# A change to a kernel

A Trainium2 kernel in raw Bass. Each change is traced through the code before it is run; then its result is given, and at the end why.

## The inputs

From the reference program:

~~~python
D_MODEL = 1024
BATCH = 1
SEQ = 512
DEPTH = 2
GRID_W = 64
CTX_LEN = 256
HEAD_DIM = 64
MIX_WIDTH = D_MODEL
ATT_WIDTH = MIX_WIDTH // 2
RET_WIDTH = MIX_WIDTH // 4
FOURIER_WIDTH = MIX_WIDTH - ATT_WIDTH - RET_WIDTH
ATT_Q_HEADS = ATT_WIDTH // HEAD_DIM
ATT_KV_HEADS = ATT_Q_HEADS // 4
ATT_GROUP = ATT_Q_HEADS // ATT_KV_HEADS
KV_WIDTH = ATT_KV_HEADS * HEAD_DIM
WINDOW = 128
BLOCK = 128
RET_HEADS = RET_WIDTH // HEAD_DIM
RET_CHUNK = 128
FOURIER_GROUPS = 4
FOURIER_DIM = FOURIER_WIDTH // FOURIER_GROUPS
PROJ_SIZES = (ATT_WIDTH, KV_WIDTH, KV_WIDTH, RET_WIDTH, RET_WIDTH, RET_WIDTH, RET_WIDTH, RET_WIDTH, FOURIER_WIDTH)
PROJ_WIDTH = ATT_WIDTH + 2 * KV_WIDTH + 5 * RET_WIDTH + FOURIER_WIDTH
D_FF = 4 * D_MODEL
N_MOD = 6
ROPE_BASE = 10000.0
EPS = 1e-6
NEG_INF = -1e30
kernel_name = 'hybrid_parallel_heads_dit_block'
_drawn_inputs = setup_inputs
def setup_inputs(seed: int = 0) -> dict:
    key = jax.random.key(seed)
    ks = jax.random.split(key, 20)
    f32 = jnp.float32
    def nrm(k, shape, scale):
        return jax.random.normal(k, shape, f32) * scale
    base_logit = jnp.asarray(np.log(2.0 ** (5 + np.arange(RET_HEADS)) - 1.0), f32)
    return {
        'x': nrm(ks[0], (BATCH, SEQ, D_MODEL), 1.0),
        'c': nrm(ks[1], (BATCH, D_MODEL), 1.0),
        'ctx': nrm(ks[2], (BATCH, CTX_LEN, D_MODEL), 1.0),
        'c_ctx': nrm(ks[3], (D_MODEL,), 1.0),
        'w_mod': nrm(ks[4], (DEPTH, D_MODEL, N_MOD * D_MODEL), 0.5 * D_MODEL ** -0.5),
        'b_mod': nrm(ks[5], (DEPTH, N_MOD * D_MODEL), 0.01),
        'norm1_g': 1.0 + nrm(ks[6], (DEPTH, D_MODEL), 0.01),
        'norm2_g': 1.0 + nrm(ks[7], (DEPTH, D_MODEL), 0.01),
        'w_in': nrm(ks[8], (DEPTH, D_MODEL, PROJ_WIDTH), D_MODEL ** -0.5),
        'w_out': nrm(ks[9], (DEPTH, MIX_WIDTH, D_MODEL), MIX_WIDTH ** -0.5),
        'q_norm_g': 1.0 + nrm(ks[10], (DEPTH, HEAD_DIM), 0.01),
        'k_norm_g': 1.0 + nrm(ks[11], (DEPTH, HEAD_DIM), 0.01),
        'attn_sink': nrm(ks[12], (DEPTH, ATT_Q_HEADS), 0.5),
        'ret_decay_logit': base_logit[None, None, :] + nrm(ks[13], (DEPTH, 2, RET_HEADS), 0.1),
        'ret_gn_g': 1.0 + nrm(ks[14], (DEPTH, RET_WIDTH), 0.01),
        'fourier_w': nrm(ks[15], (DEPTH, FOURIER_GROUPS, FOURIER_DIM, FOURIER_DIM), FOURIER_DIM ** -0.5),
        'w_ff1': nrm(ks[16], (DEPTH, D_MODEL, D_FF), D_MODEL ** -0.5),
        'w_ff2': nrm(ks[17], (DEPTH, D_FF, D_MODEL), D_FF ** -0.5),
    }
def setup_inputs(seed=0):
    import zlib
    import numpy as np
    out = dict(_drawn_inputs(seed))
    spreads = {}
    factors = {'norm1_g': 8.0,
     'norm2_g': 8.0,
     'q_norm_g': 8.0,
     'k_norm_g': 8.0,
     'attn_sink': 8.0,
     'ret_gn_g': 8.0}
    for name, (base, spread) in spreads.items():
        noise = np.random.default_rng([zlib.crc32(name.encode()), seed]).standard_normal(out[name].shape)
        drawn = base * np.exp(spread * noise) if base else spread * noise
        out[name] = jnp.asarray(drawn.astype(out[name].dtype))
    for name, factor in factors.items():
        out[name] = (out[name] * factor).astype(out[name].dtype)
    return out
~~~

## The kernel

This version passes the check below. Parts that the changes do not touch are left out, as marked.

~~~python
import concourse.bass as bass
from concourse import mybir
from contextlib import ExitStack
P = 128
D, DEPTH, LAT, CTX = 1024, 2, 512, 256
KT = D // P
NT, NL = (LAT + CTX) // P, LAT // P
COLS = LAT + CTX
HD = 64
FL, FC = LAT // 2 + 1, CTX // 2 + 1
GROUPS = [(0, 512), (512, 512), (1024, 512), (1536, 512), (2048, 256)]
DFF = 4096
# ... lines 13 to 39 left out
def build(nc, a):
# ... lines 41 to 57 left out
    (Xin, rows, maskf, modst), (Zc,), (Pb, PTs, AO, klk, modat, matt, kh), (Hhi, Hlo, tmpt), (Shi, Slo), (Pq, Pk, Pr, Pg, Pu) = overlay(
        [("Xin", [P, NT, D], fp32), ("rows", [P, 2, P], fp32), ("maskf", [P, 2, P], fp32),
         ("modst", [P, NST, UE], fp32)],
        [("Zc", [P, 2, 2, CTX], fp32)],
        [("Pb", [P, 2, 640], fp32), ("PTs", [P, 2, 640], fp32), ("AO", [P, 512], fp32), ("klk", [P, NT, 512], f32r),
         ("modat", [P, NSA, UE], fp32), ("matt", [P, 2, 2, MCH], fp32), ("kh", [P, 2, COLS], f32r)],
# ... lines 64 to 68 left out
    (Tb, Ab, sqb, _, macc), (outs,), (_, _, scr), (qT, kT, rqT, rkT) = overlay(
# ... lines 70 to 73 left out
        [("qT", [P, 4, COLS], fp32), ("kT", [P, COLS], fp32), ("rqT", [P, 2, COLS], fp32), ("rkT", [P, 2, COLS], fp32)])
# ... lines 75 to 96 left out
    gs = sb("gs", [P, DEPTH, 2, KT, 2])
# ... lines 98 to 123 left out
    psA, psB, psS = pb("psA", 1024), pb("psB", 1024), pb("psS", 1024)
    pair = [psA, psB]
    ps6, ps7 = pb("ps6", 512), pb("ps7", 512)
# ... lines 127 to 133 stand in the diff
        act pool_init mask_ready""".split()
    S = {n: stack.enter_context(nc.semaphore(n)) for n in names}
    raw_in = [stack.enter_context(nc.semaphore(f"raw_in{i}")) for i in range(3)]
# ... lines 137 to 144 left out
    TT = [NT, NL]
    CW = [COLS, LAT]
    LATENT, CONTEXT, BOTH = (0, LAT), (LAT, COLS), (0, COLS)
    NORMS = [(0, 0, BOTH), (0, 1, LATENT), (0, 1, CONTEXT), (1, 0, LATENT), (1, 0, CONTEXT), (1, 1, LATENT)]
# ... lines 149 to 158 left out
    MOD0 = 16
    MOD1 = 53
    DFT_FIRST = [28, 101]
# ... lines 162 to 165 left out
    def columns_of(span):
        return [(c0, c1, s) for c0, c1, s in ((LAT, COLS, 1), (0, LAT, 0)) if span[0] <= c0 and c1 <= span[1]]
# ... lines 168 to 203 left out
    def mod_loads(w):
        return (w - MOD0) // 2 + 1 - ((4 if w % 2 else 5) if w >= LATE else 0)
    def dft_home(l, k):
        return dft3[:, :] if k == 2 else modraw[:, (DFT_FIRST[l] + k % 3) % 2, :]
    def dft_wait(engine, l, k):
        w = DFT_FIRST[l] + k % 3
# ... lines 210 to 282 left out
    def _(sp):
# ... lines 284 to 287 left out
        def m_load(w, slot, dst, src):
            if not isinstance(w, int) or w > MOD0 + 1:
                sp.wait_ge(S["mod_used"], w - 1 - MOD0)
# ... lines 291 to 297 left out
        def proj_src(l, u):
            g, part = u // 4, u % 4
            c0, n = GROUPS[g]
# ... lines 301 to 322 left out
        def first_mod(i):
            if i >= NST:
                engine, n, _ = FIRST[i - NST]
                sp.wait_ge(S["mod_first" if engine == "DVE" else "mod_pe"], n + 1)
            w = FIRST[i][2]
            sp.dma_start(modst[:, i % NST, :].rearrange("p (k n) -> p k n", k=2), mod_src(0, w // 4, w % 4)).then_inc(modst_in[i % NST], 16)
# ... lines 329 to 349 left out
        def amid(i):
            if i == 0:
                sp.wait_ge(S["g_cent"], NT)
            if i >= NSA:
                sp.wait_ge(S["mod_used"], MID + i - NSA + 1 - MOD0)
# ... lines 355 to 358 left out
        for l in range(DEPTH):
# ... lines 360 to 372 left out
            if l:
                sp.wait_ge(S["mod_used"], DFT_FIRST[0] + 3 - MOD0)
            sp.dma_start(dft3[:, :], a["dft_lat"][2]).then_inc(S["dft_in"], 16)
            for k in range(3, NL + (l == 0)):
                sp.wait_ge(S["mod_used"], w + k - 3 + 1 - MOD0)
                src = a["dft_lat"][k] if k < NL else a["dft_ctx"]
                sp.dma_start(dft_home(l, k)[:, 0:2 * FL if k < NL else 4 * FC], src).then_inc(mod_in[(w + k % 3) % 2], 16)
            for u in range(2, UO):
                if l and u == 3:
                    sp.wait_ge(S["sc_ready"], NT + NL)
# ... lines 383 to 440 left out
    def _(pool):
# ... lines 442 to 467 left out
        def norm(n):
            c0, c1 = NORMS[n][2]
            for j in range(1, KT, 2):
                pool.wait_ge(S["a_hi"], 8 * n + j + 1)
                nc.gpsimd.tensor_tensor(Alo[:, j, c0:c1], norm_at(j)[:, c0:c1], Ahi[:, j, c0:c1], ALU.subtract).then_inc(S["a_lo_odd"], 1)
        def mid(i):
            src, acc, part, wd, w = modat[:, i % NSA, :], matt[:, i // 4], i % 4, 20 + i, MID + i - MOD0
            pool.wait_ge(modat_in[i % NSA], 16 * (i // NSA + 1))
            if i:
                pool.wait_ge(S["mod_used"], w)
# ... lines 478 to 488 left out
            nc.gpsimd.tensor_tensor(acc, acc, macc[:, :, :], ALU.add).then_inc(S["mod_used"], 1)
        def low_stash(i):
            if i == 0:
                pool.wait_ge(S["mod_used"], MID + 8 - MOD0)
# ... lines 493 to 498 left out
        for l in range(DEPTH):
            if l == 0:
                low_parts(2, 10)
                pool.wait_ge(S["late_in"], 64)
                for i in range(8):
                    low_part(10 + i)
                    if i:
                        pool.wait_ge(S["rq_ready" if i <= 4 else "rk_ready"], i if i <= 4 else i - 4)
# ... lines 507 to 513 left out
            for j in range(NT - 1):
                for d in range(2):
                    t = WALK[d][j]
                    e = 2 * j + d
                    if t < NL:
                        pool.wait_ge(S["rk_ready"], l * NL + t + 1)
# ... lines 520 to 523 left out
            def decayed_queries(t):
                if t >= 2:
                    pool.wait_ge(S["ret_ready"], l * NT + t - 1)
                for d in range(2):
                    nc.gpsimd.tensor_tensor(xq_at(t).rearrange("p (d q n) -> p d q n", d=2, q=2)[:, d], rqT[:, :, t * P:(t + 1) * P],
                                            XQ[:, d, :, :], ALU.mult).then_inc(S["xq_ready"], 1)
            pool.wait_ge(S["tr_evac"], Q_TR[l])
# ... lines 531 to 537 left out
            pool.wait_ge(S["tr_evac"], TR_FIRST[l] + len(trs[l]))
            nc.gpsimd.memset(klk[:, :, 256:512].bitcast(fp32), 0.0).then_inc(S["kl_zero"], 1)
            pool.wait_ge(S["kl_zero"], l + 1)
            for g in range(2):
# ... lines 542 to 544 left out
                q = slice(64 * g, 64 * g + 64)
# ... lines 546 to 560 left out
            if l == 0:
                pool.wait_ge(S["sc_ready"], NT)
# ... lines 563 to 587 left out
    def _(act):
# ... lines 589 to 593 left out
        def hi_static(u):
            if u < UNITS:
                sem, value = unit_through(slot_before(u)) if u >= 2 else (None, 0)
                if u == TAIL0:
                    sem, value = "mod_used", MOD1 + 48 - MOD0
                hi(slot_of(u), raw_count(u) - 1, sem, value)
# ... lines 600 to 611 left out
        def stat_squares(n, m, ready, value):
            c0, c1 = NORMS[n][2]
            if m == KT - 1 and c0 == 0:
# ... lines 615 to 618 left out
            nc.scalar.activation(sqb[:, m % 2, c0:c1], X[:, m, c0:c1], ACT.Square).then_inc(S["stat_sq"], 1)
# ... lines 620 to 624 left out
        def norm_hi(n, k):
# ... lines 626 to 628 left out
            for dst in (Ahi[:, k, :], norm_at(k)) if k % 2 and n not in WIDE_LOW else (Ahi[:, k, :],):
                for c0, c1, s in columns_of(span):
                    last = nc.scalar.activation(dst[:, c0:c1], norm_at(k)[:, c0:c1], ACT.Identity, bias=sh[:, s:s + 1])
# ... lines 632 to 659 left out
        def x_copy(m):
            act.wait_ge(S["xT_ready"], m + 1)
            nc.scalar.activation(X[:, m, :], pair[m % 2][:, 0:COLS], ACT.Copy).then_inc(S["x_ready"], 1)
        def x_square(t):
            if t == 0:
                act.wait_ge(S["xa_in"], 16 * NT)
                act.wait_ge(S["xb_in"], 16 * NT)
            link(nc.scalar.activation(sq_junk, Xin[:, t, :], ACT.Square, accum_out=ssq[:, t, 0:1]))
        def row_copy(c):
            act.wait_ge(S["mod_pe"], 4 * c + 4)
# ... lines 670 to 690 stand in the diff
        norm_root(0)
        row_copy(1)
        for l in range(DEPTH):
            u0, uf = BASE[l], BASE[l] + UP + UO
# ... lines 695 to 700 stand in the diff
            for u in range(UP):
                last_of_group = (u % 4 == 3) if u < 16 else (u == 17)
                if last_of_group:
# ... lines 704 to 724 left out
                hi_static(u0 + u + 2)
# ... lines 726 to 734 left out
            if l == 0:
                act.wait_ge(S["rk_ready"], NL)
            for j, (kind, i) in enumerate(trs[l]):
                act.wait_ge(S["tr_ready"], TR_FIRST[l] + j + 1)
# ... lines 739 to 743 left out
                else:
                    dst, src = (rqT if kind == "rq" else rkT)[:, i, 0:CW[l]], src[:, 0:CW[l]]
                nc.scalar.activation(dst, src, ACT.Copy).then_inc(S["tr_evac"], 1)
            def key_hi(g):
                for half_ in range(2):
# ... lines 749 to 755 stand in the diff
            if l == 0:
                act.wait_ge(S["mod_used"], DFT_FIRST[0] + NL + 1 - MOD0)
                for s in range(2):
                    zc = psS[:, s * 512:(s + 1) * 512].rearrange("p (a b) -> p a b", a=2)
# ... lines 760 to 769 stand in the diff
            if l == 0:
                act.wait_ge(S["y_ready"], 1)
                nc.scalar.activation(Ahi[:, 6:8, LAT:COLS], psB[:, 0:512].rearrange("p (a b) -> p a b", a=2), ACT.Copy).then_inc(S["y_hi"], 1)
            query_hi(0)
            def y_high(c):
                act.wait_ge(S["y_ready"], 2 * l + 2 + c)
                nc.scalar.activation(Ahi[:, 6 + c, 0:LAT], psS[:, c * 512:c * 512 + 512], ACT.Copy).then_inc(S["y_hi"], 1)
# ... lines 777 to 789 left out
            def attention(s):
# ... lines 791 to 797 left out
                if s < n_items:
# ... lines 799 to 801 left out
                    q = b % 2
                    act.wait_ge(S["s_max"], it + 1)
                    if it >= 2:
# ... lines 805 to 812 stand in the diff
                if s >= 12 and (s - 12) % 8 == 0 and (s - 12) // 8 < TT[l]:
                    b = (s - 12) // 8
                    act.wait_ge(S["aoT_ready"], l * NT + b + 1)
# ... lines 816 to 826 left out
            def relu(f, hpar, p, k, value, span, at=0, later=False):
                c0, c1 = span
                act.wait_ge(S["lin_ready"], value)
                nc.scalar.activation(Tb[:, k % 2, c0:c1], pair[p][:, at + c0:at + c1], ACT.Relu).then_inc(S["relu_done"], 1)
                if not later:
                    hidden_hi(f, hpar, k, span)
            def hidden_hi(f, hpar, k, span):
                c0, c1 = span
                act.wait_ge(S["h_full"], f + 1)
                nc.scalar.activation(Hhi[:, hpar, k, c0:c1], Ab[:, k % 2, c0:c1], ACT.Copy).then_inc(S["h_hi"], 1)
            first, lin, hid = (0, CW[l]) if l else LATENT, LIN_FF[l], HID[l]
            if l == 0:
# ... lines 839 to 844 left out
                hi_static(uf)
                norm_root(1)
                stat_squares(2, 0, S["resid_done"], 9)
                hi_static(uf + 1)
# ... lines 849 to 856 left out
                hi_static(uf + 2)
                for j in range(KT):
                    norm_hi(2, j)
                    if j == 5:
                        hi_static(uf + 3)
            else:
                for u in range(UO):
                    if u < 7:
                        hi_static(u0 + UP + u + 2)
# ... lines 866 to 872 left out
                hi_static(uf + 1)
# ... lines 874 to 877 left out
            for k in range(4):
                if l == 0 and k > 1 or k == 3:
                    hi_static(uf + k + 2)
                relu(hid + k, 0, k % 2, k, lin + k + 1, first, LAT if l == 0 and k >= 2 else 0, l == 1 and k < 2)
                if l and k < 2:
                    hi_static(uf + k + 3)
# ... lines 884 to 887 left out
            def half(c, par):
                for k in range(8):
                    if isinstance(c, int):
                        hi_static(uf + 6 + 8 * c + k)
# ... lines 892 to 900 left out
            if l == 0:
                end = lin + 4 + 12 * (NCHUNK - 1)
                for k in range(4):
                    hi_static(uf + 62 + k)
                    relu(32 + k, 0, k % 2, k, end + k + 1, CONTEXT)
                for k in range(4):
                    hi_static(uf + 66 + k)
# ... lines 908 to 914 stand in the diff
                        stat_squares(4, m, S["resid_done"], RES_FF[0] + 64 + m + 1)
                    for k in ks:
                        norm_hi(3, k)
            else:
                for k in range(4):
                    hi_static(uf + 62 + k)
# ... lines 921 to 924 left out
    def _(dve):
        V = nc.vector
        counts = {"rq_ready": NL, "rk_ready": NL}
# ... lines 928 to 971 left out
        def gain(l, k, t0=0, t1=KT):
            g, n = parT[:, 16 * k + 8 * l + t0:16 * k + 8 * l + t1], 1 if l == DEPTH - 1 and k else 2
            link(V.scalar_tensor_tensor(out=gs[:, l, k, t0:t1, 0:n], in0=modT[:, l, 24 * k + 8 + t0:24 * k + 8 + t1, 0:n], scalar=1.0,
# ... lines 975 to 979 left out
        def norm_low(n, j):
            l, k, span = NORMS[n]
            dve.wait_ge(S["a_hi"], 8 * n + j + 1)
            for c0, c1, s in columns_of(span):
                last = V.scalar_tensor_tensor(out=Alo[:, j, c0:c1], in0=norm_at(j)[:, c0:c1], scalar=modT[:, l, 24 * k + j, s:s + 1],
                                              in1=Ahi[:, j, c0:c1], op0=ALU.add, op1=ALU.subtract)
            last.then_inc(S[a_lo_name(j)], 1)
        def norm_full(n, j, lows=True):
# ... lines 988 to 992 left out
            for c0, c1, s in columns_of(span):
                last = V.scalar_tensor_tensor(out=norm_at(j)[:, c0:c1], in0=X[:, j, c0:c1], scalar=gs[:, l, k, j, s:s + 1],
                                              in1=(ps6, ps7)[s][:, 0:c1 - c0], op0=ALU.mult, op1=ALU.mult)
# ... lines 996 to 1009 left out
        def sq_add(n, m):
            c0, c1 = NORMS[n][2]
# ... lines 1012 to 1014 left out
            V.tensor_tensor(sq_sums[:, c0:c1], sqb[:, 0, c0:c1] if m == 1 else sq_sums[:, c0:c1], sqb[:, m % 2, c0:c1], ALU.add).then_inc(S["sq_sum"], 1)
# ... lines 1016 to 1020 left out
        def prep_gains(l):
            dve.wait_ge(S["tmp_in"], 96 * (l + 1))
            for i in range(2):
                g = qkg[:, i, :]
                link(V.tensor_tensor(ropeg[:, :, 2 * i, :], rope[:, :, 0, :], bc(g, 1, [P, NL, HD]), ALU.mult))
                for f in range(2):
                    gsw = g.rearrange("p (r f i) -> p r f i", r=2, f=2)[:, :, 1 - f, :]
                    o = ropeg[:, :, 2 * i + 1, :].rearrange("p t (r f i) -> p t r f i", r=2, f=2)
# ... lines 1029 to 1034 stand in the diff
                src = lgt[64 * s:64 * s + 64, 3, 0:8].rearrange("p (d q s) -> p d q s", d=2, s=2)
                link(V.tensor_copy(lgp[64 * s:64 * s + 64, :, :], src[:, :, :, s]), "prep_lg")
        def prep_masks(l):
# ... lines 1038 to 1041 left out
        def fourier_copy(l):
            dve.wait_ge(S["prep_w"], l + 1)
            for s in range(2):
                q = slice(64 * s, 64 * s + 64)
# ... lines 1046 to 1091 left out
        def resid(l, chunk, m, p, value, span):
            dve.wait_ge(S["lin_ready"], value)
            for c0, c1, s in columns_of(span):
                last = V.scalar_tensor_tensor(out=X[:, m, c0:c1], in0=pair[p][:, c0:c1], scalar=modT[:, l, 8 * chunk + m, s:s + 1],
                                              in1=X[:, m, c0:c1], op0=ALU.mult, op1=ALU.add)
            last.then_inc(S["resid_done"], 1)
        def late(i, acc):
            w = LATE + i
            dve.wait_ge(mod_in[w % 2], 16 * mod_loads(w))
            mod_unit(S["mod_used"], w - MOD0, 28 + i, i % 4, modraw[:, w % 2, :], acc)
        for l in range(DEPTH):
# ... lines 1103 to 1116 left out
            def q_squares(t):
# ... lines 1118 to 1123 left out
            def k_squares():
# ... lines 1125 to 1132 left out
            def qk(t):
                for v, nh, c0, i, sem in ((Pq[:, t, :], 8, 0, 0, "q_ready"), (Pk[:, t, 0:P], 2, 8, 1, "k_ready")):
# ... lines 1135 to 1137 left out
                    link(V.tensor_tensor(v3, v3, bc(srt[:, t, c0:c0 + nh], 2, [P, nh, HD]), ALU.mult))
# ... lines 1139 to 1142 left out
            def rq(t):
                rotate(Pk[:, t, 256:512], 4, rope[:, t, 2, :], rope[:, t, 3, :], 1, "rq_ready")
            def rk(t):
                dve.wait_ge(S["p_ready"], evac_index[l, 2, t])
                rotate(Pr[:, t, 0:256], 4, rope[:, t, 2, :], rope[:, t, 3, :], 1, "rk_ready")
            def centre(t):
                v = Pr[:, t, 256:512].rearrange("p (h d) -> p h d", h=4)
                dve.wait_ge(S["p_ready"], evac_index[l, 2, t])
                link(V.tensor_reduce(vm[:, t, :], v, axis=AX, op=ALU.add, negate=True), "v_sum")
# ... lines 1152 to 1162 stand in the diff
                if l == 0:
                    if u in (8, 12, 16):
                        mod_reduce(0, u // 4 + 2, u // 4)
                    if u == 4:
                        dve.wait_ge(*a_lo(0, KT - 1))
                    for w in ((14 + u,) if u < 14 else ()):
                        dve.wait_ge(mod_in[w % 2], 16 * mod_loads(w))
                        mod_unit(S["mod_used"], w - MOD0, w - 8, w % 4, modraw[:, w % 2, :], maccs[w // 4 % 2])
                for f, *args in work.get(u, []):
                    f(*args)
            def states(e0, e1):
                for e in range(e0, e1):
# ... lines 1175 to 1179 left out
                    for s in range(2):
                        for q in range(2):
                            rows_, cols_ = slice(64 * s, 64 * s + 64), slice(64 * s, 64 * s + 64)
# ... lines 1183 to 1188 left out
            dve.wait_ge(S["mod_used"], DFT_FIRST[l] + NL - MOD0)
            zb = psB[:, :].rearrange("p (a b) -> p a b", a=2)
            V.tensor_copy(zs_at(1)[:, :, 0:FL], zb[:, :, 0:FL])
            V.tensor_scalar(zs_at(1)[:, :, FL:LAT], zb[:, :, LAT - FL:0:-1], -1.0, None, ALU.mult).then_inc(S["zb_evac"], 1)
            def y_low(c):
                dve.wait_ge(S["y_hi"], 2 * l + 2 + c)
                V.tensor_tensor(Alo[:, 6 + c, 0:LAT], psS[:, c * 512:c * 512 + 512], Ahi[:, 6 + c, 0:LAT], ALU.subtract).then_inc(S["y_lo"], 1)
            def y_context():
                dve.wait_ge(S["y_hi"], 1)
                V.tensor_tensor(Alo[:, 6:8, LAT:COLS], psB[:, 0:512].rearrange("p (a b) -> p a b", a=2), Ahi[:, 6:8, LAT:COLS], ALU.subtract).then_inc(S["y_lo"], 1)
            def query_lo(b, g):
                dve.wait_ge(S["qb_hi"], 2 * (l * NT + b) + g + 1)
                q, across = slice(64 * g, 64 * g + 64), slice(64 - 64 * g, 128 - 64 * g)
                V.tensor_tensor(qs[across, b % 2, g, :, :], qT[q, :, b * P:(b + 1) * P], qs[q, b % 2, g, :, :], ALU.subtract).then_inc(S["qb_lo"], 1)
            n_items = 8 * TT[l]
            def retention(s):
                if l == 0 and s == 0:
                    y_context()
                if s < TT[l]:
                    t, r = s, l * NT + s
                    dve.wait_ge(S["sc_ready"], r + 1)
                    if t >= 2:
                        dve.wait_ge(S["ret_ready"], r - 1)
                    for d in range(2):
                        V.tensor_tensor(md_at(t, d).rearrange("p (s n) -> p s n", s=2), pair[t % 2][:, :].rearrange("p (s n) -> p s n", s=2)[:, :, 0:256],
# ... lines 1214 to 1235 left out
            def attention(s):
# ... lines 1237 to 1246 left out
                if s < n_items:
# ... lines 1248 to 1251 left out
                    link(V.reduce_max(mx[:, it % 2:it % 2 + 1], pair[it % 2][:, 0:w], axis=AX))
# ... lines 1253 to 1278 left out
            def hidden(f, hpar, k, span):
                c0, c1 = span
                dve.wait_ge(S["relu_done"], f + 1)
                V.tensor_tensor(Ab[:, k % 2, c0:c1], Tb[:, k % 2, c0:c1], Tb[:, k % 2, c0:c1], ALU.mult).then_inc(S["h_full"], 1)
                dve.wait_ge(S["h_hi"], f + 1)
                V.tensor_tensor(Hlo[:, hpar, k, c0:c1], Ab[:, k % 2, c0:c1], Hhi[:, hpar, k, c0:c1], ALU.subtract).then_inc(S["h_lo"], 1)
# ... lines 1285 to 1329 left out
            def half(c, par, streams, span=(0, CW[l])):
                def m(*ks):
                    for k in ks:
                        if streams:
                            w = c * 8 + MOD1 - 8 + k
                            dve.wait_ge(mod_in[(MOD1 + k) % 2], c * 64 + 16 * (mod_loads(MOD1 + k) - 4))
                            (mod_unit, mod_unit_lat)[2 - streams](S["mod_used"], w - MOD0, c * 8 + 32 + k, k % 4, modraw[:, (MOD1 + k) % 2, :], macc)
                        elif l == 0 and k < 3:
                            late(9 + k, macc)
                def r(*ms):
                    for i in ms:
# ... lines 1341 to 1362 left out
            if l == 0:
# ... lines 1364 to 1373 left out
                for k in range(4):
                    hidden(32 + k, 0, k, CONTEXT)
                    if k == 1:
                        fourier_copy(1)
# ... lines 1378 to 1380 left out
                        sq_add(3, m - 1)
                norm_root(3)
                def context(m):
# ... lines 1384 to 1390 stand in the diff
                        norm_full(3, j)
            else:
                with dve.Fori(0, 3) as cc:
# ... lines 1394 to 1399 left out
    def _(pe):
        mm = nc.tensor.matmul
# ... lines 1402 to 1412 left out
        def token_sums(n, squares, first, last_):
            ts = token_tiles(n)
            for t in ts:
                ins = mm(psS[:, t:t + 1], squares[:, t * P:(t + 1) * P], ones[:, :], start=(first and t == ts[0]), stop=(last_ and t == ts[-1]))
# ... lines 1417 to 1433 left out
        def fourier_weights(l):
            pe.wait_ge(S["tmp_in"], 96 * (l + 1))
            for s in range(2):
                for q in range(2):
                    last = mm(ps7[:, (2 * s + q) * HD:(2 * s + q + 1) * HD], tmpt[:, TMP_C + s * P:TMP_C + (s + 1) * P], fw[:, q, :], start=True, stop=True)
# ... lines 1439 to 1446 left out
        def keep_clock(bank, n):
            for i in range(n):
                mm(bank[:, 0:512], Whi[:, 0, 0:P], Whi[:, 0, 0:512], start=True, stop=True)
# ... lines 1450 to 1454 left out
        def first_mod(n):
            c, part, at = n // 4, n % 4, FIRST_AT["PE", n]
            pe.wait_ge(modst_in[at % NST], 16 * (at // NST + 1))
            for kk in range(2):
                last = mm(row_bank[c][0:2], csil[:, 2 * part + kk, :], modst[:, at % NST, kk * MCH:(kk + 1) * MCH],
                          start=(part == 0 and kk == 0), stop=(part == 3 and kk == 1))
            last.then_inc(S["mod_pe"], 1)
# ... lines 1462 to 1466 left out
        def x_turn(m):
# ... lines 1468 to 1473 left out
            for t in range(NT):
                last = tr(pair[m % 2][:, t * P:(t + 1) * P], Xin[:, t, m * P:(m + 1) * P])
            last.then_inc(S["xT_ready"], 1)
        first_mod(0)
        for m in range(4):
            x_turn(m)
        first_mod(1)
        for m in range(4, 8):
            x_turn(m)
        first_mod(2)
        first_mod(3)
        mod_sums(S["mod_first"], 3, 3, macc)
# ... lines 1486 to 1495 stand in the diff
        for l in range(DEPTH):
            u0, uf = BASE[l], BASE[l] + UP + UO
            tiles = proj_tiles(l)
            if l:
                pe.wait_ge(S["prep_wd"], 4)
            for u in range(UP):
# ... lines 1502 to 1509 left out
                for t, w in here:
                    if l == 0 and u == 0 and t in (1, 2):
                        first_mod(9 + t)
# ... lines 1513 to 1526 left out
                    for kk in range(nk):
# ... lines 1528 to 1532 left out
                        if w < n:
                            cs = slice(kk * n, kk * n + w)
                        else:
                            cs = slice(kk * n, (kk + 1) * n)
# ... lines 1537 to 1540 left out
                        mm(out, ah, wh, start=first, stop=False)
                        mm(out, ah, wl, start=False, stop=False)
                        last = mm(out, al, wh, start=False, stop=fin)
# ... lines 1544 to 1551 left out
                for c in ([u // 4 + 3] if l == 0 and u in (7, 11, 15) else []):
                    pe.wait_ge(S["prep_wd"], 2)
                    pe.wait_ge(S["mod_evac"], c)
                    mod_sums(S["mod_used"], 4 * c + 3 - MOD0, 4 * c - 5, maccs[c % 2])
            pe.wait_ge(S["p_ready"], max(v for (ll, _, _), v in evac_index.items() if ll == l))
            tb = [[0, 0, 0, 0], [NT, NT, NL, NL]][l]
            for j, (kind, i) in enumerate(trs[l]):
                if j >= 3:
                    pe.wait_ge(S["tr_evac"], TR_FIRST[l] + j - 2)
                dst = turn_bank(j)
                if kind == "q":
                    pe.wait_ge(S["q_ready"], tb[0] + i + 1)
                    for q in range(4):
                        last = tr(dst[:, q * P:(q + 1) * P], Pq[:, i, q * P:(q + 1) * P])
                elif kind == "k":
                    pe.wait_ge(S["k_ready"], tb[1] + NT)
                    for t in range(NT):
                        last = tr(dst[:, t * P:(t + 1) * P], Pk[:, t, 0:P])
                else:
                    pe.wait_ge(S["rq_ready"], tb[2] + NL)
                    pe.wait_ge(S["rk_ready"], tb[3] + NL)
# ... lines 1573 to 1575 left out
                last.then_inc(S["tr_ready"], 1)
            def key_values(e0, e1):
                for e in range(e0, e1):
# ... lines 1579 to 1582 left out
                    if e == 4:
                        pe.wait_ge(S["tr_evac"], TR_FIRST[l] + 9)
                    if e >= 8:
                        pe.wait_ge(S["st_ready"], 4 * (l * NST_E + 2 * (e // 2 - 4) + 2))
                    for q in range(2):
                        last = mm(kv_at(e)[:, q * P:(q + 1) * P], kz_at(e)[:, q * P:(q + 1) * P], Pr[:, t, 256 + q * P:256 + (q + 1) * P], start=True, stop=True)
# ... lines 1589 to 1593 left out
            pe.wait_ge(S["tr_evac"], TR_FIRST[l] + len(trs[l]))
            for k in range(NL):
                if k == NL - 1:
                    key_values(8, NST_E)
                dft_wait(pe, l, k)
                tab = dft_home(l, k)
                for s in range(2):
# ... lines 1601 to 1606 stand in the diff
                pe.wait_ge(S["st_ready"], 4 * 8)
                tab = dft_home(0, NL)[:, 0:4 * FC].rearrange("p (s k n) -> p s k n", s=2, k=2)
                for s in range(2):
                    for c in range(2):
                        for k in range(2):
# ... lines 1612 to 1618 stand in the diff
                pe.wait_ge(S["zc_evac"], 2)
                for c in range(2):
                    for s in range(2):
                        last = mm(psB[:, c * 256:(c + 1) * 256], WCS[:, s, c, :], Zc[:, s, c, :], start=(s == 0), stop=(s == 1))
                last.then_inc(S["y_ready"], 1)
            def fourier_out(c):
                pe.wait_ge(S["g_cent"], l * NT + TT[l] - 1 + c)
                for s in range(2):
                    last = mm(psS[:, c * 512:c * 512 + 512], WCS[:, s, c, :], zs_at(s)[:, c], start=(s == 0), stop=(s == 1))
# ... lines 1628 to 1645 stand in the diff
                    for d in range(2):
                        for h in range(4):
                            c0 = (t % 2) * 512 + d * 256 + h * HD
                            last = mm(psS[:, c0:c0 + HD], md_at(t, d)[:, HPOS[h] * P:(HPOS[h] + 1) * P], Pr[:, t, 256 + h * HD:256 + (h + 1) * HD],
                                      start=False, stop=(d == 1 and h == 3))
                    last.then_inc(S["ret_ready"], 1)
                if s < TT[l]:
# ... lines 1653 to 1658 left out
                    for d in range(2):
                        for q in range(2):
                            c0 = (t % 2) * 512 + d * 256 + q * P
                            mm(psS[:, c0:c0 + P], xq_at(t)[:, (2 * d + q) * P:(2 * d + q + 1) * P], SD[:, d, WALK[d].index(t), q, :], start=(d == 0 and q == 0), stop=False)
# ... lines 1663 to 1670 left out
            def attention(s):
# ... lines 1672 to 1675 left out
                if s < n_items:
# ... lines 1677 to 1682 left out
                    dst = pair[it % 2]
# ... lines 1684 to 1687 left out
                    two = slice(0, 3, 2) if kts[0] == 0 else slice(1, 3)
# ... lines 1689 to 1692 left out
                    if len(kts) == 5:
                        a, cs = kts[4] // 2, slice(kts[4] % 2 * P, kts[4] % 2 * P + P)
                        pieces.append((4, 5, dst[:, 4 * P:5 * P], khg[:, a, cs], klg[:, a, cs]))
                    for i0, i1, out, hi_keys, lo_keys in pieces:
                        mm(out, q, hi_keys, start=True, stop=False)
                        for i, m in edge_masks(b):
                            if i0 <= i < i1:
                                mm(dst[:, i * P:(i + 1) * P], identr[:, :], maskr[:, m, :], start=False, stop=False)
                        last = mm(out, q, lo_keys, start=False, stop=True)
                    last.then_inc(S["s_ready"], 1)
                if 2 <= s < n_items + 2:
# ... lines 1704 to 1706 left out
                    if s in (2, 10):
                        pe.wait_ge(S["y_lo"], 2 + 2 * l + (s == 10))
# ... lines 1709 to 1713 left out
                if 3 <= s < n_items + 3:
# ... lines 1715 to 1722 left out
                    for i, kt in enumerate(keys):
                        last = mm((ps6, ps7)[b % 2][:, h * HD:(h + 1) * HD], PTs[:, it % 2, i * P:(i + 1) * P],
# ... lines 1725 to 1739 left out
            def tile(dst, weights, offs, hi_, lo_, span, opens=True, closes=True):
                for i, off in enumerate(offs):
                    wh, wl = weights[0][:, off:off + P], weights[1][:, off:off + P]
                    first, fin = opens and i == 0, closes and i == len(offs) - 1
                    for wt, x, f, e in ((wh, hi_, first, False), (wh, lo_, False, False), (wl, hi_, False, fin)):
                        for c0, c1, _ in reversed(columns_of(span)):
                            last = mm(dst[:, c0:c1], wt, x[:, i, c0:c1], start=f, stop=e)
# ... lines 1747 to 1753 left out
            def mixed(u, ks):
                return tile(pair[u % 2], mixer_weights(u), k8[ks], Ahi[:, ks], Alo[:, ks], LATENT, ks.start == 4, ks.start == 0)
# ... lines 1756 to 1758 left out
            pe.wait_ge(S["y_lo"], 3 + 2 * l)
            for u in range(2):
# ... lines 1761 to 1764 left out
                mixed(u, slice(4, 8))
            pe.wait_ge(S["aoT_lo"], l * NT + TT[l])
            for u in range(UO):
                pe.wait_ge(S["lo_done"], u0 + UP + u + 1)
                if u < 2:
                    mixed(u, slice(0, 4)).then_inc(S["lin_ready"], 1)
                elif l and u == 7:
                    pe.wait_ge(S["resid_done"], RES[1] + 6)
                    tile(pair[1], mixer_weights(7), k8[0:7], Ahi[:, 0:7], Alo[:, 0:7], LATENT, True, False)
                    stats_first(5)
                    tile(pair[1], mixer_weights(7), k8[7:8], Ahi[:, 7:8], Alo[:, 7:8], LATENT, False, True).then_inc(S["lin_ready"], 1)
                else:
                    pe.wait_ge(S["resid_done"], RES[l] + u - 1)
                    tile(pair[u % 2], mixer_weights(u), k8, Ahi, Alo, LATENT).then_inc(S["lin_ready"], 1)
                if l == 0 and u < 2:
                    pe.wait_ge(S["mod_evac"], 7 + u)
                    mod_sums(S["mod_used"], MID - MOD0 + 4 * u + 3, 20 + 4 * u + 3, matt[:, u])
                if l == 0 and u == 6:
                    pe.wait_ge(S["mod_evac"], 9)
                    mod_sums(S["mod_used"], LATE - MOD0 + 3, 31, macc)
            if l == 0:
                for u in range(UO):
                    if u >= 2:
                        pe.wait_ge(S["resid_done"], 8 + u - 1)
                    tile(pair[u % 2], mixer_weights(u), k8, Ahi, Alo, CONTEXT).then_inc(S["lin_ready"], 1)
# ... lines 1790 to 1802 left out
            for k in range(KT):
                pe.wait_ge(*a_lo(n, k))
                for i in range(1 + l):
                    last = tile(pair[i], slots(uf + i), k8[k:k + 1], Ahi[:, k:k + 1], Alo[:, k:k + 1], LATENT, k == 0, k == KT - 1)
# ... lines 1807 to 1829 left out
            def ff2(c, par, k, uu, slot, span):
                pe.wait_ge(S["lo_done"], uu + 1)
                for o in range(2):
# ... lines 1833 to 1840 left out
                    tile(pair[m % 2], (Whi[:, slot, :], Wlo[:, slot, :]), offs, Hhi[:, par], Hlo[:, par], span).then_inc(S["lin_ready"], 1)
            def half(c, par, streams, span=rows_all):
                for k in range(8):
                    uu = uf + 4 + c * 8 + k
                    slot = (uf + k) % 2
                    if k < 4:
# ... lines 1847 to 1850 left out
                        tile(pair[k % 2], (Whi[:, slot, :], Wlo[:, slot, :]), k8, Ahi, Alo, rows_all).then_inc(S["lin_ready"], 1)
# ... lines 1852 to 1861 left out
            if l == 0:
# ... lines 1863 to 1867 left out
                for k in range(4):
# ... lines 1869 to 1874 left out
                    tile(pair[k % 2], slots(uu), k8, Ahi, Alo, CONTEXT).then_inc(S["lin_ready"], 1)
# ... lines 1876 to 1879 left out
                for k in range(4):
                    uu = uf + 64 + k
                    pe.wait_ge(S["lo_done"], uu + 1)
                    for o in range(2):
# ... lines 1884 to 1887 left out
                        tile(pair[o], slots(uu), offs[o], Hhi[:, 1], Hlo[:, 1], LATENT).then_inc(S["lin_ready"], 1)
# ... lines 1889 to 1906 left out
            else:
# ... lines 1908 to 1911 left out
                for k in range(4):
                    uu = uf + 60 + k
                    pe.wait_ge(S["lo_done"], uu + 1)
                    for o in range(2):
# ... lines 1916 to 1920 left out
                        tile(pair[m % 2], slots(uu), offs, Hhi[:, 1], Hlo[:, 1], LATENT).then_inc(S["lin_ready"], 1)
# ... lines 1922 to 1983 left out
~~~

## The check

Each version is built for the chip and then run in the instruction-level simulator with its race detector on. The run must end, and the outputs must be finite and agree with the reference within bounds. A version can fail by a data race, a semaphore race, a deadlock, NaN or inf, wrong values, a read of memory that it has not written, or a refusal by the build. The simulator fills memory that was never written with NaN and refuses most reads of bytes that still belong to an earlier tile.

## Change 1, to the kernel above

~~~diff
--- before.py
+++ after.py
@@ -127,7 +127,7 @@
     tokbank = [psA[:, 0:512], psA[:, 512:1024], psB[:, 0:512], psB[:, 512:1024], psS[:, 0:512], psS[:, 512:1024]]
     names = """consts_in late_in xa_in xb_in third_hi third_lo mid_step dft_in row_copied row_turned tmp_in stored rows_T par_ready csil_ready mod_pe mod_first mod_used mod_step modp_ready mod_red mod_evac xT_ready x_ready
         stat_sq stat_done sq_sum rt_sqrt rstd_ready rb_ready dve a_full a_hi a_lo_even a_lo_odd hi_done lo_done unit_done proj_ready p_ready qk_var qk_sqrt
-        q_ready k_ready rq_ready rk_ready tr_ready tr_evac za_evac zb_evac zc_evac y_ready y_hi y_lo
+        q_ready k_ready rq_ready rk_ready tr_ready tr_evac za_ready za_evac zb_evac zc_evac y_ready y_hi y_lo
         kz_ready kv_ready st_ready sc_ready md_ready sd_zero xq_ready gg_ready rot_step ret_ready g_cent g_sq g_gate g_var g_sqrt g_inv v_sum v_ready ro_ready rT_ready rT_hi rT_lo
         kq_hi kl_ready kl_zero qb_hi qb_lo s_ready s_max s_exp pt_ready pt_evac pv_ready es_in es_out ao_ready aoT_ready aoT_hi aoT_lo
         lin_ready relu_done h_full h_hi h_lo resid_done prep_lg prep_e prep_act prep_w prep_wd prep_dm out_T out_a
@@ -670,21 +670,18 @@
             if c:
                 act.wait_ge(S["row_turned"], c)
             nc.scalar.activation(mod_row, row_bank[c][0:2], ACT.Copy).then_inc(S["row_copied"], 1)
-        x_copy(0)
-        x_copy(1)
+        for m in range(4):
+            x_copy(m)
         x_square(0)
-        x_copy(2)
-        x_copy(3)
-        x_square(1)
         x_copy(4)
         x_copy(5)
-        x_square(2)
+        x_square(1)
         x_copy(6)
         x_copy(7)
+        x_square(2)
         x_square(3)
         hi_static(0)
         x_square(4)
-        hi_static(1)
         row_copy(0)
         x_square(5)
         nc.scalar.activation(warm[:, :], epst[:, :], ACT.Sqrt).then_inc(S["stat_done"], 1)
@@ -695,6 +692,7 @@
             if l == 0:
                 for k in range(KT):
                     if k == 4:
+                        hi_static(1)
                         row_copy(2)
                     norm_hi(0, k)
             tiles = proj_tiles(l)
@@ -749,7 +747,7 @@
                     nc.scalar.activation(kh[64 * half_:64 * half_ + 64, g, :], kT[64 * g:64 * g + 64, :], ACT.Copy).then_inc(S["kq_hi"], 1)
             act.wait_ge(S["mod_used"], DFT_FIRST[l] + NL - 1 - MOD0)
             key_hi(0)
-            act.wait_ge(S["mod_used"], DFT_FIRST[l] + NL - MOD0)
+            act.wait_ge(S["za_ready"], l + 1)
             za = psA[:, :].rearrange("p (a b) -> p a b", a=2)
             nc.scalar.activation(zs_at(0)[:, :, 0:FL], za[:, :, 0:FL], ACT.Copy)
             nc.scalar.activation(zs_at(0)[:, :, FL:LAT], za[:, :, LAT - FL:0:-1], ACT.Copy).then_inc(S["za_evac"], 1)
@@ -760,10 +758,10 @@
                     nc.scalar.activation(Zc[:, s, :, 0:FC], zc[:, :, 0:FC], ACT.Copy)
                     nc.scalar.activation(Zc[:, s, :, FC:CTX], zc[:, :, CTX - FC:0:-1], ACT.Copy, scale=1.0 - 2 * s).then_inc(S["zc_evac"], 1)
             key_hi(1)
-            def query_hi(b):
+            def query_hi(b, gs=(0, 1)):
                 if b >= 2:
                     act.wait_ge(S["s_ready"], ITEM_FIRST[l] + 8 * (b - 1))
-                for g in range(2):
+                for g in gs:
                     q = slice(64 * g, 64 * g + 64)
                     nc.scalar.activation(qs[q, b % 2, g, :, :], qT[q, :, b * P:(b + 1) * P], ACT.Copy).then_inc(S["qb_hi"], 1)
             n_items = 8 * TT[l]
@@ -805,8 +803,8 @@
                         act.wait_ge(S["pt_ready"], it - 1)
                     nc.scalar.activation(Pb[:, it % 2, 0:w], pair[it % 2][:, 0:w], ACT.Exp, bias=nm[:, q, h:h + 1],
                                          scale=HD ** -0.5, accum_out=den[:, q, h:h + 1]).then_inc(S["s_exp"], 1)
-                    if k == 4 and b + 1 < TT[l]:
-                        query_hi(b + 1)
+                    if k in (2, 3) and b + 1 < TT[l]:
+                        query_hi(b + 1, (k - 2,))
                     if k == 7:
                         act.wait_ge(S["es_in"], l * NT + b + 1)
                         nc.scalar.activation(es[:, :], esi[:, :], ACT.Exp).then_inc(S["es_out"], 1)
@@ -908,7 +906,7 @@
                     for m in (2 * k, 2 * k + 1):
                         stat_squares(3, m, S["resid_done"], RES_FF[0] + 56 + m + 1)
                 norm_root(3)
-                for his, ms, ks in (((0, 1), (0, 1), (0, 1)), ((2,), (), (2,)), ((3, 4), (2, 3), ()), ((5,), (), (3, 4)), ((), (4, 5), (5,)), ((6, 7), (6, 7), (6, 7))):
+                for his, ms, ks in (((0, 1), (0, 1), (0, 1)), ((2,), (), (2,)), ((3, 4), (2, 3), ()), ((5,), (), (3,)), ((), (4, 5), (4, 5)), ((6, 7), (6, 7), (6, 7))):
                     for i in his:
                         hi_static(uf + 70 + i)
                     for m in ms:
@@ -1029,6 +1027,7 @@
                     s = rope[:, :, 1, :].rearrange("p t (r f i) -> p t r f i", r=2, f=2)
                     for r in range(2):
                         link(V.tensor_tensor(o[:, :, r, f, :], s[:, :, r, f, :], bc(gsw[:, r, :], 1, [P, NL, 16]), ALU.mult))
+        def prep_logs(l):
             dve.wait_ge(S["prep_e"], l + 1)
             link(V.tensor_tensor(lgt[:, 3, 0:8], lgt[:, 3, 8:16], lgt[:, 2, 0:8], ALU.subtract), "prep_lg")
             for s in range(2):
@@ -1152,11 +1151,11 @@
                 V.scalar_tensor_tensor(out=v, in0=bc(vm[:, t, :], 2, [P, 4, HD]), scalar=1.0 / HD, in1=v, op0=ALU.mult, op1=ALU.add)\
                     .then_inc(S["v_ready"], 1)
             if l == 0:
-                work = {2: [(prep_gains, l)], 5: [(prep_masks, l)] + [(fourier_copy, 0)], 6: [(q_squares, t) for t in (0, 1, 2)], 7: [(q_squares, t) for t in (3, 4, 5)],
+                work = {2: [(prep_logs, l), (prep_gains, l)], 5: [(prep_masks, l)] + [(fourier_copy, 0)], 6: [(q_squares, t) for t in (0, 1, 2)], 7: [(q_squares, t) for t in (3, 4, 5)],
                         9: [(k_squares,)], 11: [(qk_roots,), (qk, 0)], 12: [(qk, 1)], 13: [(qk, 2)], 14: [(qk, 3)], 15: [(qk, 4)],
                         16: [(qk, 5)], 17: [(centre, t) for t in range(NT)]}
             else:
-                work = {3: [(q_squares, t) for t in range(NT)], 4: [(prep_gains, l)], 6: [(prep_masks, l)], 8: [(k_squares,)],
+                work = {3: [(q_squares, t) for t in range(NT)], 4: [(prep_gains, l), (prep_logs, l)], 6: [(prep_masks, l)], 8: [(k_squares,)],
                         9: [(qk_roots,)] + [(rq, t) for t in range(NL)] + [(qk, 0), (qk, 1)],
                         12: [(rk, t) for t in range(NL)] + [(centre, t) for t in range(NT)], 14: [(qk, t) for t in (2, 3, 4, 5)]}
             for u in range(2, UP):
@@ -1384,7 +1383,7 @@
                     resid(0, 5, m, m % 2, end + 12 + 3 * (m // 2) + m % 2 + 2, CONTEXT)
                     if 2 <= m < KT - 1:
                         sq_add(4, m - 1)
-                for ms, js in (((0, 1), (0, 1, 2)), ((2, 3), (3, 4)), ((4, 5), (5,)), ((6, 7), (6, 7))):
+                for ms, js in (((0, 1), (0, 1, 2)), ((2, 3), (3,)), ((4, 5), (4, 5)), ((6, 7), (6, 7))):
                     for m in ms:
                         context(m)
                     for j in js:
@@ -1486,10 +1485,11 @@
         pe.wait_ge(S["x_ready"], KT)
         first_mod(4)
         turn_row(0)
-        for n in range(5, 8):
-            first_mod(n)
+        first_mod(5)
         pe.wait_ge(S["mod_evac"], 1)
         spread(0)
+        first_mod(6)
+        first_mod(7)
         turn_row(1)
         first_mod(8)
         first_mod(9)
@@ -1601,6 +1601,8 @@
                     for c in range(2):
                         last = mm(pair[s][:, c * 512:c * 512 + FL], Pu[:, k, c * P:(c + 1) * P], tab[:, s * FL:(s + 1) * FL],
                                   start=(k == 0), stop=(k == NL - 1))
+                    if k == NL - 1 and s == 0:
+                        last.then_inc(S["za_ready"], 1)
                 last.then_inc(S["mod_used"], 1)
             if l == 0:
                 dft_wait(pe, 0, NL)
@@ -1612,7 +1614,15 @@
                             last = mm(psS[:, s * 512 + c * 256:s * 512 + c * 256 + FC], Pu[:, NL + k, c * P:(c + 1) * P], tab[:, s, k, :],
                                       start=(k == 0), stop=(k == 1))
                 last.then_inc(S["mod_used"], 1)
+            def scores(t):
+                tc = slice(t * P, (t + 1) * P)
+                for h in range(4):
+                    q = slice(64 * (h % 2), 64 * (h % 2) + 64)
+                    c0 = 512 * (h % 2) + P * (h // 2)
+                    last = mm(pair[t % 2][:, c0:c0 + P], rkT[q, h // 2, tc], rqT[q, h // 2, tc], start=True, stop=True)
+                last.then_inc(S["sc_ready"], 1)
             pe.wait_ge(S["za_evac"], l + 1)
+            scores(0)
             pe.wait_ge(S["zb_evac"], l + 1)
             pe.wait_ge(S["prep_wd"], 2 * l + 2)
             if l == 0:
@@ -1628,18 +1638,13 @@
                 last.then_inc(S["y_ready"], 1)
             n_items = 8 * TT[l]
             def retention(s):
-                if s < TT[l]:
+                if 1 <= s < TT[l]:
                     t, r = s, l * NT + s
-                    tc = slice(t * P, (t + 1) * P)
                     if t >= 2:
                         pe.wait_ge(S["md_ready"], 2 * (r - 1))
                     if l == 0 and t == 1:
                         pe.wait_ge(S["y_lo"], 1)
-                    for h in range(4):
-                        q = slice(64 * (h % 2), 64 * (h % 2) + 64)
-                        c0 = 512 * (h % 2) + P * (h // 2)
-                        last = mm(pair[t % 2][:, c0:c0 + P], rkT[q, h // 2, tc], rqT[q, h // 2, tc], start=True, stop=True)
-                    last.then_inc(S["sc_ready"], 1)
+                    scores(t)
                 if 1 <= s < TT[l] + 1:
                     t, r = s - 1, l * NT + s - 1
                     pe.wait_ge(S["md_ready"], 2 * r + 2)
~~~

### Trace

1. The hunks, in order.
 - names: adds semaphore `za_ready`.
 - ACT prologue: `x_copy`/`x_square` order changed. `hi_static(1)` moves from before `row_copy(0)` to k == 4 of the `norm_hi(0, k)` loop. Touches X, psA/psB, ssq, hi_done.
 - ACT za evacuation: waits `za_ready >= l+1` instead of mod_used. Touches psA, `zs_at(0)`.
 - `query_hi` gains `gs`; it is called at k = 2 and k = 3 instead of k = 4. Touches qs, qb_hi, s_ready.
 - ACT norm 3: `norm_hi(3,4)` moves one group later.
 - DVE `prep_gains`: its tail becomes `prep_logs`. At l = 0 logs run first, at l = 1 last.
 - DVE norm 3: `norm_full(3,4)` moves behind context(4), context(5).
 - PE prologue: `spread(0)` with its wait moves ahead of `first_mod(6)`, `first_mod(7)`.
 - PE DFT: `za_ready` increment at k == NL-1, s == 0.
 - PE `scores(t)` factored out; `scores(0)` goes between the za_evac and zb_evac waits.
 - PE retention: scores only for s >= 1.

2. Semaphore name. The chip has 256 semaphores per NeuronCore, of which some are reserved. The printed list is roughly 120 names, plus a few arrays. One more is declared before `S` is built from `names`, so the name exists for both users.

3. ACT prologue, x copies. Does PE stall against the new order? `x_copy(m)` waits `xT_ready >= m+1`; PE turns m = 0..3, does `first_mod(1)`, then m = 4..7. The copies still run 0,1,...,7 in order, so x_ready keeps its meaning. The squares write only junk and `ssq[:, t]`, in order t = 0..5, each after xa_in/xb_in was waited for at t == 0. The second square now follows x_copy(5) and the third x_copy(7); neither depends on PE work beyond those copies. `first_mod(1)` depends on a DMA. Closed.

4. `hi_static(1)`. The order of hi increments stays 0, 1, 2: unit 2 comes from `hi_static(u0 + u + 2)` at u = 0, after the norm loop. For u < 2 the call has `sem, value = None, 0`, so it waits only for its raw load. Could units 0..3 of the norm wait, directly or not, for unit 1's hi half? The only route is a DVE or Pool low part of unit 1 placed ahead of `norm_full(0, 0..3)`, or an SP raw load placed ahead of a needed modulation load. Those DVE and SP prologue lines are left out. In the printed part PE needs `lo_done` for a unit at its own u, and proj unit 0 needs the norms first. ACT reaches k == 4 after `norm_hi(0,3)`; `row_copy(2)` already stood at this point. Not decided by printed lines; this is a deadlock risk of modest size.

5. PE prologue. The sequence is now first_mod(4), turn_row(0), first_mod(5), wait mod_evac 1, spread(0), first_mod(6), first_mod(7), turn_row(1). The group for c = 1 (parts 0..3, start at n = 4, stop at n = 7) is open over spread(0). A `start=True` from spread into row_bank[1]'s bank would clear its written bits, and then first_mod(6) would overwrite instead of add, as the Trainium skill says for two groups in a bank and quadrant ("PSUM — Partial Sum Buffer"). turn_row(0) was already inside that group. Spread's bank and row_bank stand in left-out lines, so no collision is shown.

6. Same place, for a cycle. row_turned 1 follows `row_copy(0)`, which waits `mod_pe >= 4`. All four come from n = 0..3. `row_copy(1)` needs mod_pe 8, and ACT runs it after norm_root(0). Nothing printed makes mod_evac 1 need mod_pe above 6. The load ring waits `n+1` of an older item, in FIRST order; FIRST is left out.

7. `za_ready`. At k = 3 (NL = 4), for s = 0, c = 0 then 1 write psA with stop; the c = 1 matmul carries the increment. TensorE matmuls complete in program order, so both psA banks are finished. Then s = 1 writes psB while ACT reads psA: different banks. `last` is rebound in s = 1 and carries mod_used, so no instruction has both. The value is 1 for l = 0 and 2 for l = 1; ACT waits l+1. Single incrementer.

8. What else did the old mod_used wait order? ACT now writes `zs_at(0)` while the s = 1 matmuls of k = 3 read `Pu[:, 3, ...]` and `tab`. Is `zs_at(0)` in those bytes? The definition is left out. `dft_home(l, 3)` is a half of modraw; zs is two 512-column rows per s. key_values(8, NST_E) are issued before the s loop, so kz and Pr reads of that stretch are complete by za_ready. At l = 1, `key_hi(1)` and `query_hi(0)` follow without the old wait. kh sits in the overlay with Xin and Zc, and its g = 0 part is already written during the last DFT step; Zc is read only in l = 0. At l = 0 the zc branch's mod_used wait precedes key_hi(1). No printed overlap.

9. `scores(0)`. It writes psA columns 0..255 and 512..767. ACT's reads of psA are finished by `za_evac >= l+1`. rkT and rqT are ordered by the tr_evac wait before the DFT. Does anything use psA before DVE reads the scores? The context y matmuls write psB, `fourier_out` writes psS, zc used psS earlier. DVE may still be reading psB; scores(0) does not touch it. Heads 0 and 2 use one row half and bank, 1 and 3 the other, as the formula states, so row halves never share a bank.

10. `sc_ready` count. l = 0: scores(0) once, then t = 1..5, total 6 = NT. l = 1: 1 + 3 = 4, total NT + NL. DVE waits r+1. Could DVE now write `md_at(0, d)` over bytes PE still reads? At l = 0 `y_context()` waits `y_hi >= 1`, hence y_ready, hence the y matmuls. At l = 1 no y matmul lies there, and scores(0) follows all DFT matmuls. SP's and Pool's waits, NT+NL and NT, are still met by the last t. The t = 1 scores into psB stay behind zb_evac and, at l = 0, y_lo 1. Closed.

11. `query_hi`. For b+1 >= 2 it waits `s_ready >= ITEM_FIRST + 8*b`, all of block b-1 scored. At item k = 2 of block b, s_max it+1 has already implied s_ready beyond 8b, so it cannot block. Slot (b+1)%2 is the one block b-1 used, free then. qb_hi gets g = 0 then g = 1: after block 1 it is 2*(l*NT)+4, matching DVE's `2*(l*NT+b)+g+1`. DVE's writes to the across half are ordered through qb_hi. For b+1 = 1 no earlier `qs` block used that slot in this layer; at l = 1, slot 1 last held a `qs` block in l = 0, long finished. Closed.

12. `prep_logs`. At l = 0 it runs before the rope products. prep_e comes from ACT on lgt; does ACT wait for anything in prep_gains? Its printed body only reads qkg and rope and writes ropeg, none of which feeds lgt. The DVE wait on tmp_in now comes later, but prep_logs reads lgt values behind ACT's prep_e. Whether ACT itself waited for tmp_in is left out. At l = 1 the order is the old one.

13. Norm 3. DVE: context 0,1; full 0,1,2; context 2,3; full 3; context 4,5; full 4,5; context 6,7; full 6,7. ACT: squares 0,1; hi 0,1; hi 2; squares 2,3; hi 3; squares 4,5; hi 4,5; squares 6,7; hi 6,7. context(5) runs sq_add(4,4), which needs square 4; ACT reaches it after hi 3, supplied by full 3. Square 5 needs sqb[1], freed by sq_add(4,3) in context(4). hi 4 needs full 4, after context(5). a_hi stays in order, so `8*n+j+1` holds for DVE's lows. Whether PE awaits a_lo(3,4) inside the context pairs is left out; the projections that read it come in layer 1's loop. No printed cycle.

14. Weighing. The printed waits close for psA, sc_ready, qb_hi and norm 3. What remains unseen is the place of unit 1's low part, spread(0)'s bank and zs_at(0)'s bytes; a failure there would be a deadlock, wrong values or a data race. The riskiest new access is ACT's early read of psA, closed by the increment on the s == 0 matmul and the za_evac wait ahead of `scores(0)`. The forecast is a pass.

Verdict before the run: it passes the check (chance of passing: 73 in 100).

### Result

The version failed with a data race.

~~~text
RaceCondition: Single-core race (core 0)
WRITE(kh) without proper synchronization with prior op READ(Pu) which is PE instruction #5875, but this WRITE is only synchronized with PE instructions through #5874.
Prior Instruction I-12742 :  PE Matmult out=[dt.float32@psB_set:[[1024, 128], [1, 257]]] in=[dt.float32@modraw_set+1281:[[2048, 128], [1, 257]], dt.float32@Pu_set+768:[[1536, 128], [1, 128]]] start_tensor_calc=False stop_tensor_calc=True tile_size=(128, 128) tile_position=(0, 0) 
Current Instruction I-2447 : ACT Activation out=[dt.float32r@kh_set+768:[[1536, 64], [1, 768]]] in=[dt.float32@kT_set+49152:[[768, 64], [1, 768]], 0, 1, 0] func=ActivationFunctionType.Copy  update:S[kq_hi]++1
~~~

## Trying a fix

The message names ACT's `kh` write at +768, the g = 1 part, so `key_hi(1)`. PE #5875 reads `Pu` at 768 = 3*256, k = 3, c = 0, into psB, with `tab` at 1281 = 1024 + 257: s = 1, `modraw` slot 1. `DFT_FIRST[1]` is 101, odd, so this is layer 1. #5874 is the s = 0, c = 1 matmul carrying `za_ready`. `kh` and `Pu` share an `overlay` call; the g = 1 part evidently covers `Pu[:, 3]`. Replacing the `mod_used` wait by `za_ready` left both s = 1 matmuls unordered. Step 8 named the missing wait but dismissed it; layer 0 has the `zc` branch's later wait. ACT must wait for the full count before `key_hi(1)`; placing it there keeps the early psA evacuation and `scores(0)`.

~~~diff
--- before.py
+++ after.py
@@ -758,4 +758,5 @@
                     nc.scalar.activation(Zc[:, s, :, 0:FC], zc[:, :, 0:FC], ACT.Copy)
                     nc.scalar.activation(Zc[:, s, :, FC:CTX], zc[:, :, CTX - FC:0:-1], ACT.Copy, scale=1.0 - 2 * s).then_inc(S["zc_evac"], 1)
+            act.wait_ge(S["mod_used"], DFT_FIRST[l] + NL - MOD0)
             key_hi(1)
             def query_hi(b, gs=(0, 1)):
~~~

The restored count arrives with the last s = 1 matmul, so `kh` g = 1, `query_hi(0)` and whatever waits on their increments follow every `Pu` read. PE raises it before its `za_evac` wait, and ACT raises `za_evac` before the new wait, so no cycle forms; in layer 0 the count is already met. Layer 0 ran through, norm 3 included. The remaining risk is a hidden fault in layer 1's attention or early `md_at` writes; a pass is likely. Chance of passing: 88 in 100.

The patched version passed the check.

The run confirms the cause: with the wait ahead of `key_hi(1)` the race is gone and the check passes; the patched version was not run on a chip. The patch cures the fault. It gives up only the overlap of layer 1's `key_hi(1)` and what follows with the s = 1 matmuls; the early psA evacuation and `scores(0)` stay. That `kh` covers `Pu[:, 3]` rests on the message, since the offsets are left out. The other hunks were not tested one by one.

## Why change 1 failed

A write into bytes of a shared overlay has to wait for the last earlier access to those same bytes through any other alternative. The unpacking before `= overlay(` prints `kh` in one alternative and `(Pq, Pk, Pr, Pg, Pu)` in another. Before change 1, the `mod_used` wait ahead of `za` protected the write of `key_hi(1)` in layer 1; in layer 0 the `zc` branch's later wait protects it.

The Trainium skill's overview calls unsynchronised access by two engines a real hazard. A chip could therefore feed wrong `Pu` values to the DFT; whether ACT arrives early enough there was not tested.

The trace in hindsight. Step 8 went wrong. It asked the right question, what else the old wait ordered, and noted that "`key_hi(1)` and `query_hi(0)` follow without the old wait" at l = 1. It then tested `kh` only against "the overlay with Xin and Zc" and closed with "No printed overlap".

The same unpacking prints `Pu` as another alternative, and step 8 itself had named `Pu[:, 3, ...]` as still being read. The two waits printed before the change around `key_hi(0)` and `key_hi(1)` also showed the pattern: NL - 1 steps finished before the first half of `kh`, NL before the second. The base offsets are not printed, but a shared overlay and a removed wait were enough to keep the suspicion open.

Step 14 repeated the error by naming the early psA read as the riskiest access; that read was sound. Step 2's "roughly 120 names" is 110 on recount, 111 with `za_ready`, without consequence.

To carry over. When a wait is replaced by an earlier signal, list every later access by that engine, and by engines that wait on its increments, up to a wait that gives the old order back; a wait on something unrelated does not end the list. Test each against what the other engine may still read or write, including every alternative of a shared overlay whose bytes may overlap, separately for each layer.
